# A change to a kernel

A Trainium2 kernel in Tile. Each change is traced through the code before it is run; then its result is given, and at the end why.

## The inputs

From the reference program:

~~~python
D_MODEL = 1024
BATCH = 1
SEQ = 512
DEPTH = 1
SC_WIDTH = D_MODEL // 4
SC_GROUPS = 4
SC_KERNEL = 3
SB_HEAD_DIM = 64
SB_HEADS = (D_MODEL // 4) // SB_HEAD_DIM
SB_WIDTH = SB_HEADS * SB_HEAD_DIM
SB_BLOCK = 128
SSM_INNER = D_MODEL // 2
SSM_HEAD_DIM = 64
SSM_HEADS = SSM_INNER // SSM_HEAD_DIM
SSM_GROUPS = 2
SSM_STATE = 64
SSM_CONV = 4
SSM_CHUNK = 256
SSM_CONV_DIM = SSM_INNER + 2 * SSM_GROUPS * SSM_STATE
N_BRANCH = 3
FFN_HIDDEN = -(-8 * D_MODEL // (3 * 256)) * 256
NORM_EPS = 1e-6
N_MOD = 6
PROJ_SIZES = (SC_WIDTH, SC_WIDTH, SC_WIDTH,
              SB_WIDTH, SB_WIDTH, SB_WIDTH,
              SSM_INNER, SSM_CONV_DIM, SSM_HEADS,
              D_MODEL, D_MODEL, D_MODEL)
IN_PROJ = sum(PROJ_SIZES)
kernel_name = "hybrid_shortconv_stickbreak_ssd_block"
_drawn_inputs = setup_inputs
def setup_inputs(seed: int = 0) -> dict:
    key = jax.random.key(seed)
    ks = jax.random.split(key, 24)
    f32 = jnp.float32
    def nrm(k, shape, fan_in):
        return jax.random.normal(k, shape, f32) * (fan_in ** -0.5)
    def gain(k, shape):
        return 1.0 + 0.05 * jax.random.normal(k, shape, f32)
    dt0 = jnp.exp(jax.random.uniform(ks[14], (DEPTH, SSM_HEADS), f32,
                                     jnp.log(1e-3), jnp.log(1e-1)))
    return {
        "x": jax.random.normal(ks[0], (BATCH, SEQ, D_MODEL), f32),
        "c": jax.random.normal(ks[1], (BATCH, D_MODEL), f32),
        "mod_w": nrm(ks[2], (DEPTH, D_MODEL, N_MOD * D_MODEL), D_MODEL),
        "mod_b": 0.02 * jax.random.normal(ks[3], (DEPTH, N_MOD * D_MODEL), f32),
        "g_pre_mix": gain(ks[4], (DEPTH, D_MODEL)),
        "g_post_mix": gain(ks[5], (DEPTH, D_MODEL)),
        "g_pre_ffn": gain(ks[6], (DEPTH, D_MODEL)),
        "g_post_ffn": gain(ks[7], (DEPTH, D_MODEL)),
        "w_in": nrm(ks[8], (DEPTH, D_MODEL, IN_PROJ), D_MODEL),
        "sc_conv_w": nrm(ks[9], (DEPTH, SC_KERNEL, SC_WIDTH), SC_KERNEL),
        "ssm_conv_w": nrm(ks[10], (DEPTH, SSM_CONV, SSM_CONV_DIM), SSM_CONV),
        "ssm_conv_b": 0.02 * jax.random.normal(ks[11], (DEPTH, SSM_CONV_DIM), f32),
        "ssm_dt_bias": dt0 + jnp.log(-jnp.expm1(-dt0)),
        "ssm_a_log": jnp.log(jax.random.uniform(ks[12], (DEPTH, SSM_HEADS), f32, 1.0, 16.0)),
        "ssm_d": 1.0 + 0.1 * jax.random.normal(ks[13], (DEPTH, SSM_HEADS), f32),
        "ssm_norm_w": gain(ks[15], (DEPTH, SSM_INNER)),
        "w_sc_out": nrm(ks[16], (DEPTH, SC_WIDTH, D_MODEL), SC_WIDTH),
        "w_sb_out": nrm(ks[17], (DEPTH, SB_WIDTH, D_MODEL), SB_WIDTH),
        "w_ssm_out": nrm(ks[18], (DEPTH, SSM_INNER, D_MODEL), SSM_INNER),
        "w_o": nrm(ks[19], (DEPTH, D_MODEL, D_MODEL), D_MODEL),
        "w_ffn_in": nrm(ks[20], (DEPTH, D_MODEL, 2 * FFN_HIDDEN), D_MODEL),
        "w_ffn_out": nrm(ks[21], (DEPTH, FFN_HIDDEN, D_MODEL), FFN_HIDDEN),
    }
def setup_inputs(seed=0):
    import zlib
    import numpy as np
    out = dict(_drawn_inputs(seed))
    spreads = {}
    factors = {'ssm_conv_b': 8.0, 'ssm_d': 8.0, 'ssm_norm_w': 5.535}
    for name, (base, spread) in spreads.items():
        noise = np.random.default_rng([zlib.crc32(name.encode()), seed]).standard_normal(out[name].shape)
        drawn = base * np.exp(spread * noise) if base else spread * noise
        out[name] = __import__('jax').numpy.asarray(drawn.astype(out[name].dtype))
    for name, factor in factors.items():
        out[name] = (out[name] * factor).astype(out[name].dtype)
    return out
~~~

## The kernel

This version passes the check below. Parts that the changes do not touch are left out, as marked.

~~~python
from contextlib import ExitStack
import concourse.bass as bass
import concourse.tile as tile
from concourse import mybir
from concourse._compat import with_exitstack
F32 = mybir.dt.float32
FR = mybir.dt.float32r
AF = mybir.ActivationFunctionType
ALU = mybir.AluOpType
PSUM = bass.MemoryType.PSUM
P = 128
T = 512
NTB = T // P
D = 1024
KD = D // P
# ... lines 16 to 23 stand in the diff
C_Z, C_XBC, C_DT = 1536, 2048, 2816
C_GATE = (2824, 3848, 4872)
@with_exitstack
def hybrid_block(ctx: ExitStack, tc, x, c, mod_w, mod_b, g_pre_mix, g_post_mix, g_pre_ffn,
                 g_post_ffn, w_in, sc_conv_w, ssm_conv_w, ssm_conv_b, ssm_dt_bias, ssm_a_log,
                 ssm_d, ssm_norm_w, w_sc_out, w_sb_out, w_ssm_out, w_o, w_ffn_in, w_ffn_out,
                 out):
    nc = tc.nc
    vec, act, pool, pe = nc.vector, nc.scalar, nc.gpsimd, nc.tensor
    x, out = x[0], out[0]
    mod_w, mod_b, w_in = mod_w[0], mod_b[0], w_in[0]
# ... lines 35 to 168 stand in the diff
        i = at["use"]
        at["use"] += 1
        while at["split"] < min(i + LOOK, n_pieces):
            split_piece()
        return pieces[i]
    def mod_chunk():
        i = at["raw"]
        at["raw"] += 1
# ... lines 177 to 222 stand in the diff
            pe.matmul(pm[:, j:j + 1], acc[:, j, :], ones[:, 0:1], start=True, stop=True)
        col = sm.tile([P, 2], F32, tag="mcol", name="mcol")
        vec.tensor_scalar(col[:, 0:1], pm[:, 0:1], V[:, R_MODB + k:R_MODB + k + 1], None,
# ... lines 226 to 247 stand in the diff
        act.copy(xp[:, 3:], px[m])
        cv = t2("cv")
        def wcol(k):
            return V[:, R_SSM + 6 * k + m:R_SSM + 6 * k + m + 1]
        vec.tensor_scalar(cv, xp[:, 3:], wcol(3), V[:, R_CB + m:R_CB + m + 1], op0=ALU.mult,
# ... lines 253 to 312 stand in the diff
    vec.scalar_tensor_tensor(e_, dt, -1.0, dt, op0=ALU.mult, op1=ALU.max)
    act.activation(e_, e_, AF.Exp, scale=-1.0)
    r_ = small("r_")
    vec.tensor_scalar(r_, e_, 2.0, None, op0=ALU.add)
    vec.reciprocal(r_, r_)
# ... lines 318 to 322 left out
    for n in (15, 13, 11, 9, 7, 5, 3):
        vec.scalar_tensor_tensor(pl, pl, 1.0 / n, r2, op0=ALU.add, op1=ALU.mult)
    vec.scalar_tensor_tensor(pl, pl, 1.0, r_, op0=ALU.add, op1=ALU.mult)
    vec.tensor_scalar(dt, dt, 0.0, None, op0=ALU.max)
    vec.scalar_tensor_tensor(dt, pl, 2.0, dt, op0=ALU.mult, op1=ALU.add)
    dbg("dt", dt)
    av = cp.tile([P, NTB, 8], F32, name="av")
    vec.tensor_tensor(av, dt, aneg.unsqueeze(1).to_broadcast([P, NTB, 8]), ALU.mult)
    qT = [t2("qT") for _ in range(2)]
    kz = [t2("kz") for _ in range(4)]
# ... lines 333 to 335 left out
    for m in range(2):
        pq = bank("pq")
        cm_tile(pq, piece())
        act.activation(qT[m], pq, AF.Copy, scale=0.125)
# ... lines 340 to 346 left out
    def causal(t_):
        t4 = t_.rearrange("p (h t) -> p h t", h=4)
        pool.affine_select(out=t4, in_=t4, compare_op=ALU.is_gt, fill=0.0, base=0,
                           pattern=[[0, 4], [1, P]], channel_multiplier=-1)
    def attention():
        state = {"sps": [], "atts": []}
        def first(i, cb):
# ... lines 354 to 366 left out
            sh = t2("sb_hi", FR)
            sl = t2("sb_lo", FR)
# ... lines 369 to 387 left out
        def out_step(i, atts):
            qs = slice(i * P, (i + 1) * P)
            po = bank("po")
            for h in range(4):
                r0 = (h % 2) * 64
                for j, (cb, a_) in enumerate(atts):
                    pe.matmul(po[r0:r0 + 64, (h // 2) * P:(h // 2 + 1) * P], vblk(cb, h),
                              a_[:, h * P:(h + 1) * P], start=(j == 0),
                              stop=(j == len(atts) - 1))
            for a in range(2):
                act.copy(ybh[a][:, qs], po[:, a * P:(a + 1) * P])
                vec.tensor_tensor(ybl[a][:, qs], po[:, a * P:(a + 1) * P],
                                  ybh[a][:, qs].bitcast(F32), ALU.subtract)
        pend, out_ = None, None
        for i in range(NTB):
            for cb in range(i, -1, -1):
                nxt = (i, cb) + first(i, cb)
# ... lines 405 to 410 left out
                yield
        if out_ is not None:
            out_step(*out_)
        out_ = second(*pend)
        yield
        out_step(*out_)
# ... lines 417 to 423 stand in the diff
            o = pa[:, tb * 8:(tb + 1) * 8]
            pe.matmul(o, ut, av[:, tb, :], start=True, stop=(tb % 2 == 0))
            if tb % 2:
                pe.matmul(o, ones, av[:, tb - 1, :], start=False, stop=True)
        o = pa[:, 32:40]
        pe.matmul(o, ones, av[:, 0, :], start=True, stop=False)
        pe.matmul(o, ones, av[:, 1, :], start=False, stop=True)
        acs = cp.tile([P, 5, 8], F32, name="acs")
        vec.tensor_copy(acs, pa[:, 0:40].rearrange("p (a n) -> p a n", a=5))
        xdt = []
        for tb in range(NTB):
            pt = bank("ptx")
            for m in range(4):
                pe.transpose(pt[:, m * P:(m + 1) * P], xs[m][:, tb * P:(tb + 1) * P], ident)
            xd = t2("xdt")
            vec.tensor_tensor(v8(xd), v8(pt), dt[:, tb, :].unsqueeze(2).to_broadcast([P, 8, 64]),
                              ALU.mult)
            xdt.append(v8(xd))
            if tb % 2:
                yield
        ptb = bank("ptb")
        for tb in range(2):
            pe.transpose(ptb[:, tb * P:(tb + 1) * P], xs[4][:, tb * P:(tb + 1) * P], ident)
        btok = tp.tile([P, 2, P], F32, name="btok", bufs=1)
        act.copy(btok, ptb[:, 0:256].rearrange("p (a n) -> p a n", a=2))
        pr = bank("pr")
        for tb in range(NTB):
            pe.transpose(pr[0:8, tb * P:(tb + 1) * P], acs[:, tb, :], ident)
# ... lines 452 to 460 left out
        for tb in range(2):
# ... lines 462 to 467 left out
        for g in range(2):
# ... lines 469 to 472 left out
            for ch in range(2):
# ... lines 474 to 481 left out
                for o in (0, 256):
                    blk = m_[:, o:o + P]
                    pool.affine_select(out=blk, in_=blk, compare_op=ALU.is_ge, fill=0.0, base=0,
                                       pattern=[[1, P]], channel_multiplier=-1)
# ... lines 486 to 518 left out
        def apply(h, py, decs, ce):
            rsl = slice((h % 2) * 64, (h % 2) * 64 + 64)
            for ch in range(2):
                for j in range(2):
                    tb = 2 * ch + j
                    n = 256 - j * P
                    pe.matmul(py[rsl, tb * P:tb * P + n], xdt[tb][:, h, :],
                              decs[ch][:, j * 256:j * 256 + n], start=(j == 0),
                              stop=(j == 1 and ch == 0), skip_group_check=True)
            pe.matmul(py[rsl, 256:512], prev[:, h, :], ce[:, 0:256], start=False, stop=True,
                      skip_group_check=True)
            if h % 2:
                m = h // 2
                y = t2("ys")
                vec.scalar_tensor_tensor(y, xs[m], dcol[:, m:m + 1], py, op0=ALU.mult,
                                         op1=ALU.add)
                ys.append(y)
                dbg(f"ys{m}", y)
        prev_h, py = None, None
        for h in range(8):
            cur = decays(h)
            if h:
                if h % 2:
                    py = bank("py")
                apply(h - 1, py, *prev_h)
            prev_h = cur
# ... lines 545 to 550 stand in the diff
            if next(g, "end") == "end":
                sides.remove(g)
    sides += [attention(), ssd()]
    pump()
    yah = [t2("yah", FR) for _ in range(2)]
    yal = [t2("yal", FR) for _ in range(2)]
    cvs = []
    for m in range(2):
        p1 = bank("pscc")
        cm_tile(p1, piece())
        cc = t2("cc")
        act.copy(cc, p1)
        cvs.append(cc)
        pump()
    for m in range(2):
        p2 = bank("pscx")
        cm_tile(p2, piece())
        up = tp.tile([P, T + 3], F32, tag="xp", name="up", bufs=2)
        pool.memset(up[:, 0:2], 0.0)
        vec.tensor_tensor(up[:, 2:T + 2], p2, cvs[m], ALU.mult)
        cv = cvs[m]
        def wcol(k):
            return V[:, R_SC + 2 * k + m:R_SC + 2 * k + m + 1]
        vec.tensor_scalar(cv, up[:, 2:T + 2], wcol(2), None, op0=ALU.mult)
        for k in (1, 0):
            vec.scalar_tensor_tensor(cv, up[:, k:k + T], wcol(k), cv, op0=ALU.mult, op1=ALU.add)
        pump()
    for m in range(2):
        p3 = bank("pscb")
        cm_tile(p3, piece())
        vec.tensor_tensor(cvs[m], p3, cvs[m], ALU.mult)
# ... lines 582 to 588 stand in the diff
        sg = t2("sgz")
        sigm(sg, pz)
        vec.tensor_tensor(sg, sg, pz, ALU.mult)
        zs.append(sg)
        pump()
    def gate():
        pgt = bank("pgt")
        cm_tile(pgt, piece())
        gt = t2("gate")
        sigm(gt, pgt)
        pump()
        return gt
# ... lines 601 to 655 stand in the diff
            acc = None
            for b, (k0, nk, bh, bl) in enumerate(((0, 2, yah, yal), (2, 2, ybh, ybl),
                                                  (4, 4, ych, ycl))):
                pb = bank("pbr")
                for k in range(nk):
                    mm3(pb, hi[:, k0 + k, :], lo[:, k0 + k, :], bh[k], bl[k], k == 0,
                        k == nk - 1)
                gt = gts[2 * b + j]
                vec.tensor_tensor(gt, gt, pb, ALU.mult)
                if b:
                    vec.tensor_tensor(gt, gt, acc, ALU.add)
                acc = gt
            mh.append(t2("mh", FR))
            ml.append(t2("ml", FR))
            split(mh[m], ml[m], acc)
            dbg(f"mg{m}", acc)
# ... lines 672 to 771 stand in the diff
_OUTS = [((1, 512, 1024), 'float32')]
def kernel(**inputs):
    import numpy as _np
    import concourse.bacc as _bacc
    from concourse.bass_utils import run_bass_kernel_spmd as _run
    nc = _bacc.Bacc("TRN2", target_bir_lowering=False, num_devices=1)
    arrays, args = {}, []
    for name in _INS:
        a = _np.ascontiguousarray(inputs[name])
        arrays[f"in_{name}_dram"] = a
        args.append(nc.dram_tensor(f"in_{name}_dram", a.shape, mybir.dt.from_np(a.dtype),
                                   kind="ExternalInput").ap())
    for i, (shape, dtype) in enumerate(_OUTS):
        args.append(nc.dram_tensor(f"out_{i}_dram", shape, mybir.dt.from_np(_np.dtype(dtype)),
                                   kind="ExternalOutput").ap())
# ... lines 787 to 790 left out
~~~

## The check

Each version is built for the chip and then run in the instruction-level simulator with its race detector on. The run must end, and the outputs must be finite and agree with the reference within bounds. A version can fail by a data race, a semaphore race, a deadlock, NaN or inf, wrong values, a read of memory that it has not written, or a refusal by the build. The simulator fills memory that was never written with NaN and refuses most reads of bytes that still belong to an earlier tile. Tile gives a tile its slot at its first write; tiles of one tag take their slots in the order in which the code first writes them, while other ready work may be reordered; a deadlock over slots is found when the kernel is built. The race detector takes semaphore waits and drains, with what follows from them, as order. Queue order serves between TensorE's matmuls and transposes, except in the row-tile case below; on another engine it does not order a compute instruction's write after an earlier compute instruction's read, whatever the distance. It also counts as data races, when nothing orders them, two engines on one PSUM bank and 32-partition quadrant, reads included; two matmuls from different row tiles of one tiling mode into one bank and quadrant; and two Pool instructions in which different Q7 cores both read or both write the same 16 partitions, the cores being counted from each operand's start partition. A wait on an engine's compute instruction covers its earlier compute instructions. Most reads of SBUF or PSUM bytes last written under another tensor's name are refused, padding included.

## Change 1, to the kernel above

~~~diff
--- before.py
+++ after.py
@@ -16,8 +16,9 @@
 FFN = 2816
 MF = FFN // P
 EPS = 1e-6
-NT2 = 39
-LOOK = 2
+NT2 = 31
+LOOK = 3
+LATE = 3
 DBG = None
 C_SCB, C_SCC, C_SCX = 0, 256, 512
 C_Q, C_K, C_V = 768, 1024, 1280
@@ -35,134 +36,114 @@
     w_o, w_ffn_in, w_ffn_out = w_o[0], w_ffn_in[0], w_ffn_out[0]
     w_sc_out, w_sb_out, w_ssm_out = w_sc_out[0], w_sb_out[0], w_ssm_out[0]
     cp = ctx.enter_context(tc.tile_pool(name="cp", bufs=1))
-    wp = ctx.enter_context(tc.tile_pool(name="wp", bufs=3))
+    wp = ctx.enter_context(tc.tile_pool(name="wp", bufs=4))
     sm = ctx.enter_context(tc.tile_pool(name="sm", bufs=2))
+    gp = ctx.enter_context(tc.tile_pool(name="gp", bufs=1))
     ps = ctx.enter_context(tc.tile_pool(name="ps", bufs=8, space=PSUM))
     def bank(name):
         return ps.tile([P, 512], F32, tag="bank", name=name)
     def dbg(name, ap):
         if DBG is not None:
             DBG(nc, name, ap)
+    def half(hf):
+        return slice(hf * 512, hf * 512 + 512)
+    def blk(tb):
+        return slice(tb * P, (tb + 1) * P)
     act.preload_act_table_set("natural_log_exp_and_others")
+    hh = gp.tile([P, KD, T], FR, tag="h_hi", name="hh")
+    hl = gp.tile([P, KD, T], FR, tag="h_lo", name="hl")
+    ma = ExitStack()
+    tp = ma.enter_context(tc.tile_pool(name="tp", bufs=1))
+    def t2(name, dt=F32):
+        return tp.tile([P, 512], dt, tag="t2", name=name, bufs=NT2)
+    c8 = cp.tile([P, KD], F32, name="c8")
+    nc.scalar.dma_start(c8, c[0].rearrange("(p r) -> p r", r=KD))
+    xn = [[t2("xn") for _ in range(2)] for _ in range(NTB)]
+    for tb in range(NTB):
+        for hf in range(2):
+            nc.sync.dma_start(xn[tb][hf], x[blk(tb), half(hf)])
+    rows = cp.tile([P, P], F32, name="rows")
+    R_GMIX, R_MODB, R_SC, R_SSM, R_CB, R_NW = 0, 8, 32, 38, 62, 68
+    early = ((R_GMIX, g_pre_mix), (R_MODB, mod_b[0:2 * D].unsqueeze(0)))
+    late = ((R_SC, sc_conv_w[0]), (R_SSM, ssm_conv_w[0]), (R_CB, ssm_conv_b),
+            (R_NW, ssm_norm_w))
+    def load_rows(eng, parts):
+        for r0, src in parts:
+            s2 = src.rearrange("a (r q) -> (a r) q", q=P)
+            r0 = r0 + 32 if r0 >= 32 else r0
+            eng.dma_start(rows[r0:r0 + s2.shape[0], :], s2)
+    load_rows(nc.scalar, early)
+    eps_c = cp.tile([P, 1], F32, name="eps_c")
+    pool.memset(eps_c, EPS)
+    one_c = cp.tile([P, 1], F32, name="one_c")
+    pool.memset(one_c, 1.0)
     ident = cp.tile([P, P], F32, name="ident")
     pool.memset(ident, 0.0)
     pool.affine_select(out=ident, in_=ident, compare_op=ALU.not_equal, fill=1.0, base=0,
                        pattern=[[-1, P]], channel_multiplier=1)
     ones = cp.tile([P, P], F32, name="ones")
     pool.memset(ones, 1.0)
-    ut = cp.tile([P, P], F32, name="ut")
-    pool.affine_select(out=ut, in_=ones, compare_op=ALU.is_ge, fill=0.0, base=0,
-                       pattern=[[1, P]], channel_multiplier=-1)
-    tmpc = cp.tile([P, P], F32, name="tmpc")
-    pool.memset(tmpc, -1.0)
-    negones = cp.tile([P, P], FR, name="negones")
-    vec.tensor_copy(negones, tmpc)
-    tmpt = cp.tile([P, P], F32, name="tmpt")
-    pool.affine_select(out=tmpt, in_=tmpc, compare_op=ALU.is_ge, fill=0.0, base=0,
-                       pattern=[[-1, P]], channel_multiplier=1)
-    negtri = cp.tile([P, P], FR, name="negtri")
-    vec.tensor_copy(negtri, tmpt)
-    sel32 = wp.tile([40, 8, P], F32, tag="wraw", name="sel32", bufs=3)
-    pool.memset(sel32, 0.0)
-    for b in (0, -32):
-        pool.affine_select(out=sel32, in_=sel32, compare_op=ALU.not_equal, fill=1.0, base=b,
-                           pattern=[[-1, 8], [0, P]], channel_multiplier=1)
-    sel = cp.tile([40, 8, P], FR, name="sel")
-    vec.tensor_copy(sel, sel32)
-    one_c = cp.tile([P, 1], F32, name="one_c")
-    pool.memset(one_c, 1.0)
-    eps_c = cp.tile([P, 1], F32, name="eps_c")
-    pool.memset(eps_c, EPS)
-    c8 = cp.tile([P, KD], F32, name="c8")
-    nc.scalar.dma_start(c8, c[0].rearrange("(p r) -> p r", r=KD))
-    xt = cp.tile([P, NTB, D], F32, name="xt")
-    for tb in range(NTB):
-        nc.sync.dma_start(xt[:, tb, :], x[tb * P:(tb + 1) * P, :])
-    rows = cp.tile([P, P], F32, name="rows")
-    pool.memset(rows, 0.0)
-    R_GMIX, R_GFFN, R_MODB, R_SC, R_SSM, R_CB, R_NW = 0, 8, 16, 64, 70, 94, 100
-    for r0, src in ((R_GMIX, g_pre_mix), (R_GFFN, g_pre_ffn), (R_MODB, mod_b.unsqueeze(0)),
-                    (R_SC, sc_conv_w[0]), (R_SSM, ssm_conv_w[0]), (R_CB, ssm_conv_b),
-                    (R_NW, ssm_norm_w)):
-        n = 1
-        for s in src.shape:
-            n *= s
-        s2 = src.rearrange("a (r q) -> (a r) q", q=P)
-        nc.scalar.dma_start(rows[r0:r0 + n // P, :], s2)
+    onesr = cp.tile([P, P], FR, name="onesr")
+    pool.memset(onesr.bitcast(F32), 1.0)
+    load_rows(nc.gpsimd, late)
     dtb = cp.tile([P, 8], F32, name="dtb")
-    nc.scalar.dma_start(dtb, ssm_dt_bias[0].partition_broadcast(P))
+    nc.gpsimd.dma_start(dtb, ssm_dt_bias[0].partition_broadcast(P))
     aneg = cp.tile([P, 8], F32, name="aneg")
-    nc.scalar.dma_start(aneg, ssm_a_log[0].partition_broadcast(P))
+    nc.gpsimd.dma_start(aneg, ssm_a_log[0].partition_broadcast(P))
     dsk = cp.tile([P, 8], F32, name="dsk")
-    nc.scalar.dma_start(dsk, ssm_d[0].partition_broadcast(P))
-    pv = bank("pv")
-    pe.transpose(pv[:, :P], rows, ident)
-    V = cp.tile([P, P], F32, name="V")
-    vec.tensor_copy(V, pv[:, :P])
-    b1p = cp.tile([P, KD], F32, name="b1p")
-    vec.tensor_scalar(b1p, V[:, R_MODB + 8:R_MODB + 16], 1.0, None, op0=ALU.add)
+    nc.gpsimd.dma_start(dsk, ssm_d[0].partition_broadcast(P))
     sc8 = cp.tile([P, KD], F32, name="sc8")
     act.activation(sc8, c8, AF.Exp, scale=-1.0)
     vec.tensor_scalar(sc8, sc8, 1.0, None, op0=ALU.add)
     vec.reciprocal(sc8, sc8)
     vec.tensor_tensor(sc8, sc8, c8, ALU.mult)
-    act.activation(aneg, aneg, AF.Exp)
-    vec.tensor_scalar(aneg, aneg, -1.0, None, op0=ALU.mult)
-    dcol = cp.tile([P, 4], F32, name="dcol")
-    for m in range(4):
-        vec.tensor_copy(dcol[0:64, m:m + 1], dsk[0:64, 2 * m:2 * m + 1])
-        vec.tensor_copy(dcol[64:128, m:m + 1], dsk[64:128, 2 * m + 1:2 * m + 2])
     def rstd_from(dst, ssum, n):
         act.activation(dst, ssum, AF.Ln, scale=1.0 / n, bias=eps_c)
         act.activation(dst, dst, AF.Exp, scale=-0.5)
-    def mod_acc(acc, mw, nr=KD):
-        vec.tensor_scalar(acc, mw[:, 0], sc8[:, 0:1], None, op0=ALU.mult)
-        for r in range(1, nr):
-            vec.scalar_tensor_tensor(acc, mw[:, r], sc8[:, r:r + 1], acc, op0=ALU.mult,
-                                     op1=ALU.add)
     def split(hi, lo, src):
         act.copy(hi, src)
         vec.tensor_tensor(lo, src, hi.bitcast(F32), ALU.subtract)
+    def mm3(o, whi, wlo, xhi, xlo, start, stop):
+        pe.matmul(o, whi, xhi, start=start, stop=False)
+        pe.matmul(o, whi, xlo, start=False, stop=False)
+        pe.matmul(o, wlo, xhi, start=False, stop=stop)
+    def sigm(dst, src):
+        act.activation(dst, src, AF.Exp, scale=-1.0)
+        act.activation(dst, dst, AF.Ln, bias=one_c)
+        act.activation(dst, dst, AF.Exp, scale=-1.0)
     chunks, pieces, raws = [], [], []
     at = {"dma": 0, "split": 0, "use": 0, "raw": 0}
+    def raw_tile():
+        return wp.tile([P, 2048], F32, tag="wraw", name="wraw", bufs=3)
     def w_cols(src, c0):
-        chunks.append(("cols", [(0, KD, src[:, c0:c0 + 256])], 256, 2))
-    def w_rows(src, r0, nk, fs, ncol):
-        chunks.append(("rows", [(0, nk, src[r0 * P:(r0 + nk) * P, fs])], ncol,
+        chunks.append(("cols", [[(0, KD, src[:, c0:c0 + 256])]], 256, 2))
+    def w_rows(src, k0, nk, fs, ncol):
+        chunks.append(("rows", [[(0, nk, src[k0 * P:(k0 + nk) * P, fs])]], ncol,
                        nk * ncol // 1024))
     def load_chunk():
-        kind, parts, ncol, npc = chunks[at["dma"]]
+        kind, groups, ncol, npc = chunks[at["dma"]]
         at["dma"] += 1
-        raw = wp.tile([P, 2048], F32, tag="wraw", name="wraw", bufs=3)
-        raw = raw.rearrange("p (k n) -> p k n", n=ncol)
-        if kind == "pair":
-            for j, (k0, nk, src) in enumerate(parts):
-                nc.sync.dma_start(raw[:, :, j * P:(j + 1) * P],
-                                  src.rearrange("(k p) n -> p k n", p=P))
-            parts, kind = [], "cols"
-        for k0, nk, src in parts:
-            pat = "(p k) n -> p k n" if kind == "mod" else "(k p) n -> p k n"
-            nc.sync.dma_start(raw[:, k0:k0 + nk, :], src.rearrange(pat, k=nk))
+        got = []
+        for parts in groups:
+            raw = raw_tile().rearrange("p (k n) -> p k n", n=ncol)
+            for k0, nk, src in parts:
+                pat = "(p k) n -> p k n" if kind == "mod" else "(k p) n -> p k n"
+                nc.sync.dma_start(raw[:, k0:k0 + nk, :], src.rearrange(pat, k=nk))
+            got.append(raw)
         if kind == "mod":
-            raws.append(raw)
+            raws.append(got[0])
         for j in range(npc):
-            pieces.append((kind, raw, ncol, j))
+            for raw in got:
+                pieces.append((kind, raw, ncol, j))
     def split_piece():
         while at["split"] >= len(pieces):
             load_chunk()
         kind, raw, ncol, j = pieces[at["split"]]
-        n = {"cols": P, "v": 264, "rows": ncol}[kind]
-        nk = 1024 // ncol if kind != "cols" else KD
-        hi = wp.tile([P, 1056], FR, tag="whi", name="whi")[:, 0:nk * n]
-        lo = wp.tile([P, 1056], FR, tag="wlo", name="wlo")[:, 0:nk * n]
-        hi = hi.rearrange("p (k n) -> p k n", n=n)
-        lo = lo.rearrange("p (k n) -> p k n", n=n)
-        if kind == "cols":
-            split(hi, lo, raw[:, :, j * P:(j + 1) * P])
-        else:
-            split(hi[:, :, 0:ncol], lo[:, :, 0:ncol], raw[:, j * nk:(j + 1) * nk, :])
-        if kind == "v":
-            split(hi[:, :, 256:264], lo[:, :, 256:264], wdr[:, j * nk:(j + 1) * nk, :])
+        n = P if kind == "cols" else ncol
+        nk = 1024 // n
+        hi = wp.tile([P, 1024], FR, tag="whi", name="whi").rearrange("p (k n) -> p k n", n=n)
+        lo = wp.tile([P, 1024], FR, tag="wlo", name="wlo").rearrange("p (k n) -> p k n", n=n)
+        split(hi, lo, raw[:, :, blk(j)] if kind == "cols" else raw[:, j * nk:(j + 1) * nk, :])
         pieces[at["split"]] = (hi, lo)
         at["split"] += 1
     def piece():
@@ -177,46 +158,40 @@
         while len(raws) <= i:
             load_chunk()
         return raws[i]
-    def mm3(o, whi, wlo, xhi, xlo, start, stop):
-        pe.matmul(o, whi, xhi, start=start, stop=False)
-        pe.matmul(o, whi, xlo, start=False, stop=False)
-        pe.matmul(o, wlo, xhi, start=False, stop=stop)
-    gp = ctx.enter_context(tc.tile_pool(name="gp", bufs=1))
-    hh = gp.tile([P, KD, T], FR, tag="h_hi", name="hh")
-    hl = gp.tile([P, KD, T], FR, tag="h_lo", name="hl")
-    G2 = gp.tile([P, D], F32, name="G2")
-    ma = ExitStack()
-    tp = ma.enter_context(tc.tile_pool(name="tp", bufs=NT2))
-    def t2(name, dt=F32, tag="t2", bufs=NT2):
-        return tp.tile([P, 512], dt, tag=tag, name=name, bufs=bufs)
-    ss = sm.tile([P, NTB, 2], F32, name="ss1")
-    rs = sm.tile([P, NTB], F32, name="rs1")
-    xn = [[t2("xn") for _ in range(2)] for _ in range(NTB)]
+    def mod_acc(acc, mw):
+        vec.tensor_scalar(acc, mw[:, 0], sc8[:, 0:1], None, op0=ALU.mult)
+        for r in range(1, KD):
+            vec.scalar_tensor_tensor(acc, mw[:, r], sc8[:, r:r + 1], acc, op0=ALU.mult,
+                                     op1=ALU.add)
+    ss = sm.tile([P, NTB, 2], F32, name="ss1", bufs=1)
+    rs = sm.tile([P, NTB], F32, name="rs1", bufs=1)
     for tb in range(NTB):
         for hf in range(2):
-            fs = slice(hf * 512, hf * 512 + 512)
-            act.activation(xn[tb][hf], xt[:, tb, fs], AF.Square,
-                           accum_out=ss[:, tb, hf:hf + 1])
+            sq = t2("sqx")
+            act.activation(sq, xn[tb][hf], AF.Square, accum_out=ss[:, tb, hf:hf + 1])
     vec.tensor_tensor(rs, ss[:, :, 0], ss[:, :, 1], ALU.add)
     rstd_from(rs, rs, D)
-    for tb in range(NTB):
-        for hf in range(2):
-            fs = slice(hf * 512, hf * 512 + 512)
-            vec.tensor_scalar(xn[tb][hf], xt[:, tb, fs], rs[:, tb:tb + 1], None, op0=ALU.mult)
+    pv = bank("pv")
+    pe.transpose(pv[:, 0:24], rows[0:24, :], ident[0:24, 0:24])
+    V = cp.tile([P, 72], F32, name="V")
+    vec.tensor_copy(V[:, 0:24], pv[:, 0:24])
+    b1p = cp.tile([P, KD], F32, name="b1p")
+    vec.tensor_scalar(b1p, V[:, R_MODB + 8:R_MODB + 16], 1.0, None, op0=ALU.add)
     px = [bank(f"xbc{m}") for m in range(6)]
     for k in range(KD):
-        mwt = wp.tile([P, KD, 2, P], F32, tag="wraw", name="mw", bufs=3)
+        mwt = raw_tile().rearrange("p (r j n) -> p r j n", r=KD, j=2)
         for j in range(2):
             nc.sync.dma_start(
                 mwt[:, :, j, :],
                 mod_w[:, j * D + k * P:j * D + (k + 1) * P].rearrange("(p r) n -> p r n", r=KD))
-        wr = wp.tile([P, 768], F32, tag="wraw", name="wxr", bufs=3)
-        nc.sync.dma_start(wr, w_in[k * P:(k + 1) * P, C_XBC:C_XBC + 768])
-        wh = wp.tile([P, 768], FR, tag="whi", name="wxh")
-        wl = wp.tile([P, 768], FR, tag="wlo", name="wxl")
-        split(wh, wl, wr)
+        wr = tp.tile([P, 768], F32, tag="wxr", name="wxr", bufs=2)
+        nc.sync.dma_start(wr, w_in[blk(k), C_XBC:C_XBC + 768])
         acc = sm.tile([P, 2, P], F32, tag="macc", name="macc")
         mod_acc(acc, mwt)
+        if k % 4 == 0:
+            for tb in range(NTB):
+                vec.tensor_scalar(xn[tb][k // 4], xn[tb][k // 4], rs[:, tb:tb + 1], None,
+                                  op0=ALU.mult)
         pt = bank("pt")
         pm = bank("pm")
         for j in range(2):
@@ -226,22 +201,51 @@
                           op0=ALU.add)
         vec.tensor_scalar(col[:, 1:2], pm[:, 1:2], b1p[:, k:k + 1],
                           V[:, R_GMIX + k:R_GMIX + k + 1], op0=ALU.add, op1=ALU.mult)
+        wh = wp.tile([P, 768], FR, tag="whi", name="wxh")
+        wl = wp.tile([P, 768], FR, tag="wlo", name="wxl")
+        act.copy(wh, wr)
+        pool.tensor_tensor(wl, wr, wh.bitcast(F32), ALU.subtract)
         for tb in range(NTB):
-            pe.transpose(pt[:, tb * P:(tb + 1) * P],
-                         xn[tb][k // 4][:, (k % 4) * P:(k % 4 + 1) * P], ident)
+            pe.transpose(pt[:, blk(tb)], xn[tb][k // 4][:, blk(k % 4)], ident)
         h32 = t2("h32")
         act.activation(hh[:, k, :], pt, AF.Identity, scale=col[:, 1:2], bias=col[:, 0:1])
         act.activation(h32, pt, AF.Identity, scale=col[:, 1:2], bias=col[:, 0:1])
         vec.tensor_tensor(hl[:, k, :], h32, hh[:, k, :].bitcast(F32), ALU.subtract)
         for m in range(6):
-            mm3(px[m], wh[:, m * P:(m + 1) * P], wl[:, m * P:(m + 1) * P], hh[:, k, :],
-                hl[:, k, :], k == 0, k == KD - 1)
+            mm3(px[m], wh[:, blk(m)], wl[:, blk(m)], hh[:, k, :], hl[:, k, :], k == 0,
+                k == KD - 1)
     dbg("hh", hh.bitcast(F32))
-    def sigm(dst, src):
-        act.activation(dst, src, AF.Exp, scale=-1.0)
-        act.activation(dst, dst, AF.Ln, bias=one_c)
-        act.activation(dst, dst, AF.Exp, scale=-1.0)
-    xs = [None] * 6
+    pv = bank("pv2")
+    pe.transpose(pv[:, 32:72], rows[64:104, :], ident[64:104, 64:104])
+    vec.tensor_copy(V[:, 32:72], pv[:, 32:72])
+    ut = tp.tile([P, P], F32, name="ut")
+    pool.affine_select(out=ut, in_=ones, compare_op=ALU.is_ge, fill=0.0, base=0,
+                       pattern=[[1, P]], channel_multiplier=-1)
+    negones = tp.tile([P, P], FR, name="negones")
+    pool.memset(negones.bitcast(F32), -1.0)
+    tmpt = t2("tmpt")
+    pool.affine_select(out=tmpt[:, 0:P], in_=negones.bitcast(F32), compare_op=ALU.is_ge, fill=0.0,
+                       base=0, pattern=[[-1, P]], channel_multiplier=1)
+    negtri = tp.tile([P, P], FR, name="negtri")
+    vec.tensor_copy(negtri, tmpt[:, 0:P])
+    sel = tp.tile([40, 8, P], FR, name="sel")
+    for q in range(2):
+        s_ = t2("sel32")
+        s4 = s_[0:40].rearrange("p (h t) -> p h t", h=4)
+        pool.memset(s4, 0.0)
+        for b in (0, -32):
+            pool.affine_select(out=s4, in_=s4, compare_op=ALU.not_equal, fill=1.0,
+                               base=b - 4 * q, pattern=[[-1, 4], [0, P]], channel_multiplier=1)
+        vec.tensor_copy(sel[:, 4 * q:4 * q + 4, :], s4)
+    act.activation(aneg, aneg, AF.Exp)
+    vec.tensor_scalar(aneg, aneg, -1.0, None, op0=ALU.mult)
+    dcol = cp.tile([P, 4], F32, name="dcol")
+    d2 = dsk.rearrange("p (m e) -> p m e", e=2)
+    vec.tensor_copy(dcol[0:64, :], d2[0:64, :, 0])
+    vec.tensor_copy(dcol[64:128, :], d2[64:128, :, 1])
+    x16 = gp.tile([P, 8, T], F32, tag="x16", name="xs")
+    xs = [x16[:, m, :] for m in range(6)]
+    vt = [x16[:, 6 + m, :] for m in range(2)]
     for m in (4, 5, 0, 1, 2, 3):
         xp = tp.tile([P, T + 3], F32, tag="xp", name="xp", bufs=2)
         pool.memset(xp[:, 0:3], 0.0)
@@ -253,60 +257,71 @@
                           op1=ALU.add)
         for k in (2, 1, 0):
             vec.scalar_tensor_tensor(cv, xp[:, k:k + T], wcol(k), cv, op0=ALU.mult, op1=ALU.add)
-        xs[m] = t2("xs")
         sigm(xs[m], cv)
         pool.tensor_tensor(xs[m], cv, xs[m], ALU.mult)
         dbg(f"xs{m}", xs[m])
     def cm_tile(pt, w):
         for k in range(KD):
             mm3(pt, w[0][:, k, :], w[1][:, k, :], hh[:, k, :], hl[:, k, :], k == 0, k == KD - 1)
-    wdr = cp.tile([P, KD, 8], F32, name="wdr")
-    nc.scalar.dma_start(wdr, w_in[:, C_DT:C_DT + 8].rearrange("(k p) n -> p k n", p=P))
-    chunks.append(("v", [(0, KD, w_in[:, C_V:C_V + 256])], 256, 2))
     def w_mod(part, q4):
         n0 = part * D + q4 * 256
-        chunks.append(("mod", [(0, KD, mod_w[:, n0:n0 + 256])], 256, 0))
+        chunks.append(("mod", [[(0, KD, mod_w[:, n0:n0 + 256])]], 256, 0))
     def w_proj(mp):
         cs = slice(mp * 256, (mp + 1) * 256)
-        chunks.append(("cols", [(0, 2, w_sc_out[:, cs]), (2, 2, w_sb_out[:, cs]),
-                                (4, 4, w_ssm_out[:, cs])], 256, 2))
-    mods = [(p_, q4) for p_ in (2, 3, 4, 5) for q4 in range(4)]
+        chunks.append(("cols", [[(0, 2, w_sc_out[:, cs]), (2, 2, w_sb_out[:, cs]),
+                                 (4, 4, w_ssm_out[:, cs])]], 256, 2))
+    mods = [(p_, q4) for p_ in (2, 3, 4) for q4 in range(4)]
+    MODS_AT = (1, 1, 2)
+    w_rows(w_in, 0, KD, slice(C_V, C_V + 256), 256)
     for c0 in (C_Q, C_K, C_SCC, C_SCX, C_SCB, C_Z, C_Z + 256):
         w_cols(w_in, c0)
     for b in range(3):
         w_cols(w_in, C_GATE[b])
+    nm = 0
     for mp in range(4):
-        for j in range(3):
+        for b in range(3):
             if mp < 3:
-                w_cols(w_in, C_GATE[j] + (mp + 1) * 256)
-            w_mod(*mods[4 * mp + j])
-        w_mod(*mods[4 * mp + 3])
+                w_cols(w_in, C_GATE[b] + (mp + 1) * 256)
+                for _ in range(MODS_AT[b]):
+                    w_mod(*mods[nm])
+                    nm += 1
         w_proj(mp)
     for _ in range(2):
         for kp in range(4):
             w_rows(w_o, 2 * kp, 2, slice(0, D), D)
-    for m in range(MF):
-        chunks.append(("pair", [(0, KD, w_ffn_in[:, m * P:(m + 1) * P]),
-                                (0, KD, w_ffn_in[:, FFN + m * P:FFN + (m + 1) * P])], 256, 2))
+    for mp in range(MF // 2):
+        chunks.append(("cols", [[(0, KD, w_ffn_in[:, o + mp * 256:o + (mp + 1) * 256])]
+                                for o in (0, FFN)], 256, 2))
     for hf in range(2):
         for k0 in range(0, MF, 4):
-            w_rows(w_ffn_out, k0, min(4, MF - k0), slice(hf * 512, hf * 512 + 512), 512)
-    n_pieces = sum(ch[3] for ch in chunks)
-    vt = [t2("vt") for _ in range(2)]
+            w_rows(w_ffn_out, k0, min(4, MF - k0), half(hf), 512)
+            if hf == 0 and k0 // 4 < 4:
+                w_mod(5, k0 // 4)
+    n_pieces = sum(ch[3] * len(ch[1]) for ch in chunks)
     dt = cp.tile([P, NTB, 8], F32, name="dt")
-    pvts = [bank("pvt") for _ in range(NTB)]
-    for k in range(KD):
-        if k % 4 == 0:
-            vh, vl = piece()
-        for tb in range(NTB):
-            tsl = slice(tb * P, (tb + 1) * P)
-            mm3(pvts[tb][:, 0:264], hh[:, k, tsl], hl[:, k, tsl], vh[:, k % 4, :],
-                vl[:, k % 4, :], k == 0, k == KD - 1)
+    wdr = cp.tile([P, KD, 8], F32, name="wdr")
+    nc.gpsimd.dma_start(wdr, w_in[:, C_DT:C_DT + 8].rearrange("(k p) n -> p k n", p=P))
+    wdh = cp.tile([P, KD, 8], FR, name="wdh")
+    wdl = cp.tile([P, KD, 8], FR, name="wdl")
+    split(wdh, wdl, wdr)
+    pdt = bank("pdt")
+    for tb in range(NTB):
+        for k in range(KD):
+            mm3(pdt[:, tb * 8:tb * 8 + 8], hh[:, k, blk(tb)], hl[:, k, blk(tb)], wdh[:, k, :],
+                wdl[:, k, :], k == 0, k == KD - 1)
+    vec.tensor_tensor(dt, pdt[:, 0:32].rearrange("p (t n) -> p t n", n=8),
+                      dtb.unsqueeze(1).to_broadcast([P, NTB, 8]), ALU.add)
+    pvts = [bank("pvt") for _ in range(2)]
+    vws = [piece(), piece()]
+    for tb in range(NTB):
+        for k in range(KD):
+            vh, vl = vws[k // 4]
+            mm3(pvts[tb // 2][:, (tb % 2) * 256:(tb % 2) * 256 + 256], hh[:, k, blk(tb)],
+                hl[:, k, blk(tb)], vh[:, k % 4, :], vl[:, k % 4, :], k == 0, k == KD - 1)
+    for a in range(2):
+        act.copy(vt[a], pvts[a])
     def vblk(tb, h):
         return vt[tb // 2][:, (tb % 2) * 256 + h * 64:(tb % 2) * 256 + h * 64 + 64]
-    for tb in range(NTB):
-        vec.tensor_tensor(dt[:, tb, :], pvts[tb][:, 256:264], dtb, ALU.add)
-        act.copy(vt[tb // 2][:, (tb % 2) * 256:(tb % 2) * 256 + 256], pvts[tb][:, 0:256])
     def small(name):
         return sm.tile([P, NTB, 8], F32, tag="dts", name=name, bufs=4)
     e_ = small("e_")
@@ -417,7 +432,10 @@
         yield
     def v8(t):
         return t.rearrange("p (h d) -> p h d", h=8)
-    ys = []
+    ys, zs = [], []
+    yc16 = gp.tile([P, 8, T], FR, tag="x16", name="yc")
+    ych = [yc16[:, m, :] for m in range(4)]
+    ycl = [yc16[:, 4 + m, :] for m in range(4)]
     def ssd():
         pa = bank("pa")
         for tb in range(NTB):
@@ -545,6 +563,31 @@
             yield
         apply(7, py, *prev_h)
         yield
+        while len(zs) < 4:
+            yield
+        for g in range(2):
+            sqs = []
+            for j in range(2):
+                m = 2 * g + j
+                vec.tensor_tensor(ys[m], ys[m], zs[m], ALU.mult)
+                sq = t2("sqy")
+                act.activation(sq, ys[m], AF.Square)
+                sh, sl = t2("sqh", FR), t2("sql", FR)
+                split(sh, sl, sq)
+                sqs += [sh, sl]
+            yield
+            pg = bank("pg")
+            for j in range(4):
+                pe.matmul(pg, onesr, sqs[j], start=(j == 0), stop=(j == 3))
+            rg = t2("rg")
+            rstd_from(rg, pg, 256)
+            for j in range(2):
+                m = 2 * g + j
+                vec.scalar_tensor_tensor(ys[m], ys[m], V[:, R_NW + m:R_NW + m + 1], rg,
+                                         op0=ALU.mult, op1=ALU.mult)
+                split(ych[m], ycl[m], ys[m])
+                dbg(f"yc{m}", ys[m])
+        yield
     sides = []
     def pump():
         for g in list(sides):
@@ -582,7 +625,6 @@
         split(yah[m], yal[m], cvs[m])
         dbg(f"ya{m}", cvs[m])
         pump()
-    zs = []
     for m in range(4):
         pz = bank("pzz")
         cm_tile(pz, piece())
@@ -601,55 +643,40 @@
     gts = [gate() for _ in range(6)]
     while sides:
         pump()
-    ych = [t2("ych", FR) for _ in range(4)]
-    ycl = [t2("ycl", FR) for _ in range(4)]
-    for g in range(2):
-        pg = bank("pg")
-        for j in range(2):
-            m = 2 * g + j
-            vec.tensor_tensor(ys[m], ys[m], zs[m], ALU.mult)
-            sq = t2("sqy")
-            act.activation(sq, ys[m], AF.Square)
-            pe.matmul(pg, ones, sq, start=(j == 0), stop=(j == 1))
-        rg = t2("rg")
-        rstd_from(rg, pg, 256)
-        for j in range(2):
-            m = 2 * g + j
-            vec.scalar_tensor_tensor(ys[m], ys[m], V[:, R_NW + m:R_NW + m + 1], rg,
-                                     op0=ALU.mult, op1=ALU.mult)
-            split(ych[m], ycl[m], ys[m])
-            dbg(f"yc{m}", ys[m])
     G1, SH, SC = ([t2(n) for _ in range(2)] for n in ("G1", "SH", "SC"))
-    G2h = [G2[:, 0:512], G2[:, 512:1024]]
-    rows_of = {2: (G1, g_post_mix, 0.0), 3: (SH, None, 0.0), 4: (SC, g_pre_ffn, 1.0),
-               5: (G2h, g_post_ffn, 0.0)}
+    rows_of = {2: (G1, g_post_mix, 0.0), 3: (SH, None, 0.0), 4: (SC, g_pre_ffn, 1.0)}
     def mod_step(part, q4):
         dsts, gain, plus = rows_of[part]
         n0 = part * D + q4 * 256
         if gain is not None and q4 % 2 == 0:
-            nc.scalar.dma_start(dsts[q4 // 2],
+            nc.gpsimd.dma_start(dsts[q4 // 2],
                                 gain[0, q4 * 256:q4 * 256 + 512].partition_broadcast(P))
         dst = dsts[q4 // 2][:, (q4 % 2) * 256:(q4 % 2) * 256 + 256]
         brow = sm.tile([1, 256], F32, tag="brow", name="brow", bufs=2)
-        nc.scalar.dma_start(brow, mod_b[n0:n0 + 256].unsqueeze(0))
-        mwt = mod_chunk()
+        nc.gpsimd.dma_start(brow, mod_b[n0:n0 + 256].unsqueeze(0))
         acc = sm.tile([P, 256], F32, tag="macc", name="macc2")
-        mod_acc(acc, mwt)
+        mod_acc(acc, mod_chunk())
         vec.tensor_tensor(acc[0:1, :], acc[0:1, :], brow, ALU.add)
+        ah = sm.tile([P, 256], FR, tag="mah", name="mah", bufs=1)
+        al = sm.tile([P, 256], FR, tag="mal", name="mal", bufs=1)
+        split(ah, al, acc)
         pm = bank("pmr")
-        pe.matmul(pm[:, 0:256], ones, acc, start=True, stop=True)
+        pe.matmul(pm[:, 0:256], onesr, ah, start=True, stop=False)
+        pe.matmul(pm[:, 0:256], onesr, al, start=False, stop=True)
         if gain is None:
             act.copy(dst, pm[:, 0:256])
         else:
             vec.scalar_tensor_tensor(dst, pm[:, 0:256], plus, dst, op0=ALU.add, op1=ALU.mult)
     mh, ml = [], []
+    nm = 0
     for mp in range(4):
         nxt = []
         for b in range(3):
             if mp < 3:
                 nxt += [gate(), gate()]
-            mod_step(*mods[4 * mp + b])
-        mod_step(*mods[4 * mp + 3])
+                for _ in range(MODS_AT[b]):
+                    mod_step(*mods[nm])
+                    nm += 1
         for j in range(2):
             m = 2 * mp + j
             hi, lo = piece()
@@ -672,100 +699,135 @@
         gts = nxt
     h2h = gp.tile([P, KD, T], FR, tag="h_hi", name="h2h")
     h2l = gp.tile([P, KD, T], FR, tag="h_lo", name="h2l")
+    x1 = gp.tile([P, NTB, D], F32, tag="x16", name="x1")
+    for tb in range(NTB):
+        nc.gpsimd.dma_start(x1[:, tb, :], x[blk(tb), :])
+    def wo_mm(pos, tb, w, k):
+        for hf in range(2):
+            mm3(pos[hf], mh[k][:, blk(tb)], ml[k][:, blk(tb)], w[0][:, 0, half(hf)],
+                w[1][:, 0, half(hf)], k == 0, k == KD - 1)
+    def x1_chain(tb, pos):
+        st = sm.tile([P, 6], F32, tag="st", name="st", bufs=4)
+        for hf in range(2):
+            sq = t2("sq2")
+            act.activation(sq, pos[hf], AF.Square, accum_out=st[:, hf:hf + 1])
+        vec.tensor_tensor(st[:, 0:1], st[:, 0:1], st[:, 1:2], ALU.add)
+        rstd_from(st[:, 2:3], st[:, 0:1], D)
+        xms = []
+        for hf in range(2):
+            t_ = t2("t2k")
+            xv = x1[:, tb, half(hf)]
+            vec.scalar_tensor_tensor(t_, pos[hf], st[:, 2:3], G1[hf], op0=ALU.mult,
+                                     op1=ALU.mult)
+            vec.tensor_tensor(xv, xv, t_, ALU.add)
+            act.activation(t_, xv, AF.Square, accum_out=st[:, 3 + hf:4 + hf])
+            xm = t2("xm")
+            pool.tensor_tensor(xm, xv, SC[hf], ALU.mult)
+            xms.append(xm)
+        vec.tensor_tensor(st[:, 3:4], st[:, 3:4], st[:, 4:5], ALU.add)
+        rstd_from(st[:, 5:6], st[:, 3:4], D)
+        for hf in range(2):
+            vec.scalar_tensor_tensor(xms[hf], xms[hf], st[:, 5:6], SH[hf], op0=ALU.mult,
+                                     op1=ALU.add)
+        return xms
+    def h2_tiles(tb, xms):
+        for q in range(2):
+            pt = bank("pt2")
+            for j in range(4):
+                pe.transpose(pt[:, blk(j)], xms[q][:, blk(j)], ident)
+            p3 = pt.rearrange("p (k t) -> p k t", k=4)
+            dst = slice(4 * q, 4 * q + 4)
+            act.copy(h2h[:, dst, blk(tb)], p3)
+            vec.tensor_tensor(h2l[:, dst, blk(tb)], p3, h2h[:, dst, blk(tb)].bitcast(F32),
+                              ALU.subtract)
+    todo = []
     for tp2 in range(2):
-        pos = [[bank("pwo") for _ in range(2)] for _ in range(2)]
-        for kp in range(4):
-            w2 = [piece(), piece()]
-            for a in range(2):
-                tb = 2 * tp2 + a
-                tsl = slice(tb * P, (tb + 1) * P)
-                for kk in range(2):
-                    k = 2 * kp + kk
-                    for hf in range(2):
-                        fs = slice(hf * 512, hf * 512 + 512)
-                        mm3(pos[a][hf], mh[k][:, tsl], ml[k][:, tsl], w2[kk][0][:, 0, fs],
-                            w2[kk][1][:, 0, fs], k == 0, k == KD - 1)
-        for a in range(2):
-            tb = 2 * tp2 + a
-            tsl = slice(tb * P, (tb + 1) * P)
-            st = sm.tile([P, 6], F32, tag="st", name="st", bufs=4)
-            for hf in range(2):
-                sq = t2("sq2")
-                act.activation(sq, pos[a][hf], AF.Square, accum_out=st[:, hf:hf + 1])
-            vec.tensor_tensor(st[:, 0:1], st[:, 0:1], st[:, 1:2], ALU.add)
-            rstd_from(st[:, 2:3], st[:, 0:1], D)
-            for hf in range(2):
-                fs = slice(hf * 512, hf * 512 + 512)
-                t_ = t2("t2k")
-                vec.scalar_tensor_tensor(t_, pos[a][hf], st[:, 2:3], G1[hf], op0=ALU.mult,
-                                         op1=ALU.mult)
-                vec.tensor_tensor(xt[:, tb, fs], xt[:, tb, fs], t_, ALU.add)
-                act.activation(t_, xt[:, tb, fs], AF.Square, accum_out=st[:, 3 + hf:4 + hf])
-            vec.tensor_tensor(st[:, 3:4], st[:, 3:4], st[:, 4:5], ALU.add)
-            rstd_from(st[:, 5:6], st[:, 3:4], D)
-            for q in range(2):
-                fs = slice(q * 512, q * 512 + 512)
-                xm = t2("xm")
-                vec.scalar_tensor_tensor(xm, xt[:, tb, fs], st[:, 5:6], SC[q], op0=ALU.mult,
-                                         op1=ALU.mult)
-                vec.tensor_tensor(xm, xm, SH[q], ALU.add)
-                pt = bank("pt2")
-                for j in range(4):
-                    pe.transpose(pt[:, j * P:(j + 1) * P], xm[:, j * P:(j + 1) * P], ident)
-                p3 = pt.rearrange("p (k t) -> p k t", k=4)
-                act.copy(h2h[:, 4 * q:4 * q + 4, tsl], p3)
-                vec.tensor_tensor(h2l[:, 4 * q:4 * q + 4, tsl], p3,
-                                  h2h[:, 4 * q:4 * q + 4, tsl].bitcast(F32), ALU.subtract)
-    dbg("x1", xt)
+        tbs = (2 * tp2, 2 * tp2 + 1)
+        pos = {tb: [bank("pwo") for _ in range(2)] for tb in tbs}
+        ws = {}
+        for k in range(KD - LATE):
+            ws[k] = piece()
+            for tb in tbs:
+                wo_mm(pos[tb], tb, ws[k], k)
+            if todo and k >= 2:
+                h2_tiles(*todo.pop(0))
+        for k in range(KD - LATE, KD):
+            ws[k] = piece()
+        for tb in tbs:
+            for k in range(KD - LATE, KD):
+                wo_mm(pos[tb], tb, ws[k], k)
+            todo.append((tb, x1_chain(tb, pos[tb])))
+    def ffn_mm(pt, w, ts, first, last):
+        for k in range(KD):
+            mm3(pt[:, ts], w[0][:, k, :], w[1][:, k, :], h2h[:, k, ts], h2l[:, k, ts], k == 0,
+                k == KD - 1)
+    lo_t, hi_t, all_t = slice(0, 256), slice(256, 512), slice(0, 512)
+    pf = {}
+    fw = {}
+    for i in range(4):
+        pf[i], fw[i] = bank("pf"), piece()
+        ffn_mm(pf[i], fw[i], lo_t, True, False)
+        if i == 1:
+            h2_tiles(*todo.pop(0))
+    h2_tiles(*todo.pop(0))
+    dbg("x1", x1)
     ma.close()
     fp = ctx.enter_context(tc.tile_pool(name="fp", bufs=1))
     fq = ctx.enter_context(tc.tile_pool(name="fq", bufs=2))
     fh = fp.tile([P, MF, T], FR, name="fh")
     fl = fp.tile([P, MF, T], FR, name="fl")
-    for mp in range(MF // 2):
-        for j in range(2):
-            m = 2 * mp + j
+    for i in range(4):
+        ffn_mm(pf[i], fw[i], hi_t, False, True)
+    for m in range(MF):
+        if m < 2:
+            pg, pu = pf[2 * m], pf[2 * m + 1]
+        else:
             pg, pu = bank("pfg"), bank("pfu")
             for pt in (pg, pu):
-                hi, lo = piece()
-                for k in range(KD):
-                    mm3(pt, hi[:, k, :], lo[:, k, :], h2h[:, k, :], h2l[:, k, :], k == 0,
-                        k == KD - 1)
-            f = fq.tile([P, T], F32, tag="f", name="f")
-            sigm(f, pg)
-            vec.tensor_tensor(f, f, pg, ALU.mult)
-            vec.tensor_tensor(f, f, pu, ALU.mult)
-            split(fh[:, m, :], fl[:, m, :], f)
-    so = sm.tile([P, NTB, 4], F32, name="so")
+                ffn_mm(pt, piece(), all_t, True, True)
+        f = fq.tile([P, T], F32, tag="f", name="f")
+        sigm(f, pg)
+        vec.tensor_tensor(f, f, pg, ALU.mult)
+        vec.tensor_tensor(f, f, pu, ALU.mult)
+        split(fh[:, m, :], fl[:, m, :], f)
+    so = sm.tile([P, NTB, 4], F32, name="so", bufs=1)
     y0 = gp.tile([P, NTB, 512], F32, tag="h_hi", name="y0")
-    KG = 4
+    tt = gp.tile([P, 8, 512], F32, tag="h_lo", name="tt")
+    G2 = [tt[:, 0, :], tt[:, 1, :]]
+    rows_of[5] = (G2, g_post_ffn, 0.0)
+    def fo_mm(o, tb, w, k0):
+        for k in range(2):
+            mm3(o, fh[:, k0 + k, blk(tb)], fl[:, k0 + k, blk(tb)], w[0][:, k, :], w[1][:, k, :],
+                k0 + k == 0, k0 + k == MF - 1)
+    NPF = MF // 2
     for hf in range(2):
-        fs = slice(hf * 512, hf * 512 + 512)
         acc = [bank(f"pfo{tb}") for tb in range(NTB)]
-        for k0 in range(0, MF, KG):
-            nk = min(KG, MF - k0)
-            w2 = [piece() for _ in range(nk // 2)]
+        ws = {}
+        for i in range(NPF - LATE):
+            w = piece()
             for tb in range(NTB):
-                tsl = slice(tb * P, (tb + 1) * P)
-                for k in range(nk):
-                    wh, wl = w2[k // 2]
-                    mm3(acc[tb], fh[:, k0 + k, tsl], fl[:, k0 + k, tsl], wh[:, k % 2, :],
-                        wl[:, k % 2, :], k0 + k == 0, k0 + k == MF - 1)
+                fo_mm(acc[tb], tb, w, 2 * i)
+            if hf == 0 and i % 2 == 1 and i // 2 < 4:
+                mod_step(5, i // 2)
+        for i in range(NPF - LATE, NPF):
+            ws[i] = piece()
         for tb in range(NTB):
-            sq = fq.tile([P, 512], F32, tag="f", name="sq4")
-            act.activation(sq, acc[tb], AF.Square, accum_out=so[:, tb, hf:hf + 1])
+            for i in range(NPF - LATE, NPF):
+                fo_mm(acc[tb], tb, ws[i], 2 * i)
+            act.activation(tt[:, 2 + tb, :], acc[tb], AF.Square, accum_out=so[:, tb, hf:hf + 1])
             if hf == 0:
-                vec.tensor_tensor(y0[:, tb, :], acc[tb], G2[:, fs], ALU.mult)
-    for tb in range(NTB):
-        vec.tensor_tensor(so[:, tb, 2:3], so[:, tb, 0:1], so[:, tb, 1:2], ALU.add)
-        rstd_from(so[:, tb, 3:4], so[:, tb, 2:3], D)
-        y1 = fq.tile([P, 512], F32, tag="f", name="y1")
-        vec.scalar_tensor_tensor(y1, acc[tb], so[:, tb, 3:4], G2[:, 512:1024], op0=ALU.mult,
-                                 op1=ALU.mult)
-        vec.scalar_tensor_tensor(xt[:, tb, 0:512], y0[:, tb, :], so[:, tb, 3:4],
-                                 xt[:, tb, 0:512], op0=ALU.mult, op1=ALU.add)
-        vec.tensor_tensor(xt[:, tb, 512:1024], xt[:, tb, 512:1024], y1, ALU.add)
-        nc.sync.dma_start(out[tb * P:(tb + 1) * P, :], xt[:, tb, :])
+                vec.tensor_tensor(y0[:, tb, :], acc[tb], G2[0], ALU.mult)
+                continue
+            xa, xb = x1[:, tb, 0:512], x1[:, tb, 512:1024]
+            y1 = tt[:, 6 + tb % 2, :]
+            vec.tensor_tensor(y1, acc[tb], G2[1], ALU.mult)
+            vec.tensor_tensor(so[:, tb, 2:3], so[:, tb, 0:1], so[:, tb, 1:2], ALU.add)
+            rstd_from(so[:, tb, 3:4], so[:, tb, 2:3], D)
+            vec.scalar_tensor_tensor(xa, y0[:, tb, :], so[:, tb, 3:4], xa, op0=ALU.mult,
+                                     op1=ALU.add)
+            nc.sync.dma_start(out[blk(tb), 0:512], xa)
+            vec.scalar_tensor_tensor(xb, y1, so[:, tb, 3:4], xb, op0=ALU.mult, op1=ALU.add)
+            nc.scalar.dma_start(out[blk(tb), 512:1024], xb)
 _INS = ['x', 'c', 'mod_w', 'mod_b', 'g_pre_mix', 'g_post_mix', 'g_pre_ffn', 'g_post_ffn', 'w_in',
         'sc_conv_w', 'ssm_conv_w', 'ssm_conv_b', 'ssm_dt_bias', 'ssm_a_log', 'ssm_d',
         'ssm_norm_w', 'w_sc_out', 'w_sb_out', 'w_ssm_out', 'w_o', 'w_ffn_in', 'w_ffn_out']
~~~

### Trace

1. The hunks in order.
- Constants: `NT2` 39→31, `LOOK` 2→3, new `LATE = 3`.
- Setup: `wp` bufs 4; `gp` and `tp` open early; x goes into eight `xn` tiles; `rows` loads in two parts; `onesr`; new `raw_tile`, grouped chunks, `split_piece`.
- Norm and xBC loop: `sqx` tiles, `wxr` tag, Pool makes `wl`, scaling in place at k = 0 and 4.
- After the loop: second row transpose, `ut`, `negones`, `negtri`, `sel`, `dcol`, and `x16` holding xs and vt.
- Chunk list: `MODS_AT`, paired FFN groups, part 5 moved late. dt gets its own bank, v two.
- ssd: `yc16` on tag `x16`; gated norm moved inside the generator.
- Tail: `x1` on `x16`, late matmuls, half-token FFN start, `tt` on `h_lo`, two output DMAs.

2. Does `V` hold written values? Early rows: 8 at 0, then 2048/128 = 16 at 8, so 0..23; `rows[0:24]` is exact. Late rows shift by 32: 6 at 64..69, 24 at 70..93, 6 at 94..99, 4 at 100..103. The second transpose reads 64..103 and writes columns 32..71. The last index is `R_NW + 3` = 71 in a tile of 72. Columns 24..31 are unwritten, and no printed line reads them. `ident[64:104, 64:104]` is the identity on the same partitions as its input. `pv2` is a separate bank tile from `pv`, so row tiles do not meet unordered in one bank.

3. xBC loop. Squares read `xn` before any scaling. k=0 scales half 0 and k=4 scales half 1; k=7 reads half 1. Banks: px six, plus pt and pm, eight; `pv` is released by its copy. `mwt` is [P,8,2,128], so `mw[:, r]` matches acc [P,2,P]. `pool.tensor_tensor(wl, wr, wh.bitcast(F32), ...)` has only SBUF operands, which Pool may touch. All Pool operands in this loop start at partition 0, so the Q7 cores stay aligned.

4. Constants. `sel` for q=1: p - h + b - 4 = 0 gives p = h+4 and h+36, as the old eight-row pattern did. `negones` and `onesr` are written through a float32 view and read as float32r; ±1.0 is exact in value. Would the builder want a rounding writer? The Trainium skill does not say; that stays a small risk. `dcol` copies keep start partitions 0 and 64 on both sides.

5. Name shadowing: ssd assigns `blk = m_[:, o:o + P]`, making `blk` local there. The added ssd lines never call `blk(...)`; they index with `j`, `m` and `g`. Closed.

6. Space, FFN phase (bytes per partition, printed tiles). Old: wp 49920, gp 36864, fp+fq 94208, cp about 25976, sm about 5056: 212024. New: wp 4·4096·2 + 24576 = 57344; gp 49152; fp+fq 94208; cp about 3808; sm about 6960: 211472. That is 552 less than a version that built, and unseen cp and sm tiles are common to both. Mixer phase: the old printed sum is about 202872, the new 117264 + 63488 + 6144 + 4160 + 5632 + 1024 = 197712. Both fit.

7. t2 slots. Eight tiles (six xs, two vt) left the tag and `NT2` fell by eight. At mp=2 before the j loop, with yb left out: ya 4, mh/ml 8, gts 6, nxt 6, G1/SH/SC 6 = 30 of 31. The old count, also without yb, had ych/ycl 8 more, 38 of 39. Would yb add 4? Then the old code would count 42 of 39 at that point, and it built; perhaps yb lives elsewhere. The moved norm adds four split tiles, sq and rg, at a time with ya 4, ys 4, zs 4 and up to 6 gates: 24, yb left out. It fits.

8. `x16` has one slot: is `yc16` first written before the last read of xs/vt in program order? That would be a cycle only if that read in turn waited for the write. Pumps: 1 at start, 2-3 scc, 4-5 scx, 6-7 scb, 8-11 z, then 12-17 gates. Attention has ten (i, cb) trips, one yield each, then one more before its last `out_step`, which runs at pump 12. The printed yields of ssd are two in xdt, eight over h and one after `apply(7)`: eleven. On the printed yields alone, at pump 12 `zs` has four entries, so ssd leaves the while loop, but attention is first in `sides`. ssd then does squares and yields; `split(ych[0], ...)` comes at pump 13. On that count the last vt read precedes it by one pump, and the last `xs[m]` read is in `apply(7)` at pump 11. Unseen yields in ssd only add slack; lines 405 to 410 are left out and might delay attention, which is not assumed.

9. Next `x16` tenant: `x1` is first written by DMA after the merge loop, whose mm3 calls are the last readers of ych/ycl. Closed.

10. Weight pieces: four whi slots. v: the second call splits 0..3, exactly four. In w_o, the call for k=7 splits 8 and 9 while 5, 6, 7 are held: five live. Does this lock? Only the first write of piece 9 waits; the matmuls on 5, 6 and 7 already have their tiles, and the release of 5 needs only those matmuls. Other ready work may be reordered past the blocked write, so there is no cycle. FFN start: fw 0..3 fill all slots, pieces 4 and 5 wait, and the `hi_t` matmuls need only fw and h2 tiles. In FFN out, ws 8..10 with lookahead behave likewise.

11. wraw, three slots. At mp, b=2: the first gate's lookahead loads mod, mod, proj, three raws, and the g2 raw has already been split by the previous lookahead. Paired FFN: pieces alternate g, u, g, u; the second raw of the next chunk waits for piece 2's split. Part 5: chunk, mod, chunk, three. Orders match `MODS_AT` on both sides, 12 mods, and four mods at i = 1, 3, 5, 7. FFN out has 5·2+1 = 11 pieces per half, equal to `NPF`.

12. PSUM accumulation. In `pvts`, `pdt` and `pf`, two groups share a bank, but each finishes before the next start. The Trainium skill's PSUM page says that first_mm clears bits and not data, so finished columns survive; in `pf`, `hi_t` starts after `lo_t` stopped. Banks: pos 4 plus pt2; pf 4 plus pt2; pfo 4 plus pmr. All within eight.

13. Token order: `lo_t` needs tb 0 and 1, popped at k=2 and 3 of the second pass. tb 2 is popped at i==1 and tb 3 after the loop, before `hi_t`. `ma.close()` follows the last t2 use; the later `mod_step` uses sm and `tt`. `G2` columns are all written by i=7, before y0. `tt` slices 0-1, 2-5 and 6-7 are disjoint, and the tile follows the last h2l read.

14. Weighing. No printed line gives a fault. The riskiest new access is the `yc16` write into the single `x16` slot, which the pump count of step 8 puts after the last read. Residual risks are the float32 view memsets, unseen yields, and held pieces beyond four slots. The forecast is a pass.

Verdict before the run: it passes the check (chance of passing: 79 in 100).

### Result

The version passed the check.

## Why change 1 passed

A near version produced NaN or inf:

~~~text
NonfiniteError: pv_146 has 1024 nan elements, 25%
~~~

From that version to this one:

~~~diff
--- before.py
+++ after.py
@@ -173,7 +173,7 @@
     rstd_from(rs, rs, D)
     pv = bank("pv")
-    pe.transpose(pv[:, 0:32], rows[0:32, :], ident[0:32, 0:32])
+    pe.transpose(pv[:, 0:24], rows[0:24, :], ident[0:24, 0:24])
     V = cp.tile([P, 72], F32, name="V")
-    vec.tensor_copy(V[:, 0:32], pv[:, 0:32])
+    vec.tensor_copy(V[:, 0:24], pv[:, 0:24])
     b1p = cp.tile([P, KD], F32, name="b1p")
     vec.tensor_scalar(b1p, V[:, R_MODB + 8:R_MODB + 16], 1.0, None, op0=ALU.add)
~~~

The easiest break is in the partly filled `rows` tile. The change drops `pool.memset(rows, 0.0)` and leaves a gap: `early` writes 8 rows at 0 and 16 at 8, so rows 0..23. `late` is shifted by `r0 + 32` and writes 64..103. Rows 24..63 and 104..127 are never written, and by the checker's stated rule such bytes hold NaN.

Two lines keep the reads inside the written rows. `pe.transpose(pv[:, 0:24], rows[0:24, :], ident[0:24, 0:24])` takes exactly the early rows. `pe.transpose(pv[:, 32:72], rows[64:104, :], ident[64:104, 64:104])` takes exactly the late ones: 6 + 24 + 6 + 4 = 40.

The near version transposed `rows[0:32, :]`, which includes rows 24..31. Its message fits: the output is 128 × 32 = 4096 elements, and 8 unwritten rows give 8 × 128 = 1024 NaN, 25%.

`V[:, 0:24]` follows the same bound. Columns 24..31 of `V` stay unwritten, and no printed line reads them: the early users end at `R_MODB` + 15 = 23, and the late ones start at `R_SC` = 32 and end at `R_NW` + 3 = 71. In the passing kernel before the change, the DMAs wrote rows 0..103 without a gap, and the memset covered rows 104..127 for the full-width transpose.

On a chip. No chip run of this version is shown, and a pass in the simulator leaves that open.

The trace in hindsight. The forecast was right. Step 2 decided it: it counted rows 0..23 as written, called `rows[0:24]` exact, and matched 64..103 to the second transpose. It did not say that a wider read would meet NaN.

Step 10 is false in "the call for k=7 splits 8 and 9": with `LOOK = 3` the call for k=6 already split 8, so k=7 splits only 9. Five live is still right.

Step 12 is false in "two groups share a bank" for `pdt`, which holds four, one per `tb`. They run one after another.

Step 7 guessed that "yb lives elsewhere", which is false: `ybh` and `ybl` are `t2` tiles, so its counts leave out four; and step 8 rested on left-out lines. The pass settles, for this build and the simulator, the float32 view memsets, the single `x16` slot and the held pieces.

To carry over. When a change removes the memset of a tile filled by several DMAs and leaves a gap between them, list the rows each DMA writes and check that every transpose and copy reads only those rows.
